# Encoder layer: gated short convolution, then gated feed-forward, with RMS norms

A Trainium2 kernel in Tile, and a series of changes to it. Each change is traced through the code, then its result is given.

The kernel treats 1024 prompt and 256 sample tokens as ten tiles of 128 rows and works in three phases, each with its own pool. Every product with a weight matrix runs on TensorE as three products of a high and a low F32R part; ScalarE writes the high part and VectorE the remainder in `split`. Weights follow the list `order`: after the first three, which come through `stage`, `ensure` loads them on the sync queue into two `raw` slots and splits them into the three-slot `ring` or into tiles named in `home`. Phase one forms the gated convolution into `z`; phase two projects, normalizes, stores `x1d` and transposes into `h2`; phase three accumulates the feed-forward product in `yacc` and stores the rows. The scheduler derives all semaphores and slot waits from the recorded accesses, and it may move ready work past work that waits for a slot.

## The inputs

The reference program's inputs, by name, type and shape:

~~~text
x_prompt: float32 [1, 1024, 1024]
x_sample: float32 [1, 256, 1024]
norms: float32 [1, 4, 1024]
conv_w_in: float32 [1, 1024, 3072]
conv_w: float32 [1, 3, 1024]
conv_w_out: float32 [1, 1024, 1024]
mlstm_w_in: float32 [0, 1024, 3104]
mlstm_b_gate: float32 [0, 32]
mlstm_norm: float32 [0, 1024]
mlstm_w_out: float32 [0, 1024, 1024]
ffn_w_in: float32 [1, 1024, 5632]
ffn_w_out: float32 [1, 2816, 1024]
~~~

## The kernel

This version passes the check below.

~~~python
from contextlib import ExitStack
import concourse.bass as bass
import concourse.tile as tile
from concourse import mybir
from concourse._compat import with_exitstack
from concourse.masks import make_identity
F32 = mybir.dt.float32
F32R = mybir.dt.float32r
AF = mybir.ActivationFunctionType
ALU = mybir.AluOpType
P = 128
D = 1024
KD = D // P
H = D // 2
SEQ_P, SEQ_S = 1024, 256
T = SEQ_P + SEQ_S
NT = T // P
F = 2816
KF = F // P
EPS = 1e-6
CH = [(0, 512), (512, 512), (1024, 256)]
GROUPS = [[2 * j, 2 * j + 1] for j in range(9)] + [[18, 19, 20, 21]]
@with_exitstack
def encoder_kernel(ctx: ExitStack, tc: tile.TileContext, xT, x, g0T, gB, cwT, w1, w2, w3, w4, out_p, out_s):
    nc = tc.nc
    PS = bass.MemoryType.PSUM
    const = ctx.enter_context(tc.tile_pool(name="const", bufs=1))
    tmp = ctx.enter_context(tc.tile_pool(name="tmp", bufs=3))
    raws = ctx.enter_context(tc.tile_pool(name="raws", bufs=2))
    ring = ctx.enter_context(tc.tile_pool(name="ring", bufs=3))
    big = ctx.enter_context(tc.tile_pool(name="big", bufs=1))
    ps = ctx.enter_context(tc.tile_pool(name="ps", bufs=8, space=PS))
    dram = ctx.enter_context(tc.tile_pool(name="dram", bufs=1, space=bass.MemoryType.DRAM))
    nhalf = const.tile([P, 4], F32, tag="nhalf", name="nhalf")
    nc.vector.memset(nhalf, -0.5)
    g0 = const.tile([P, KD], F32, tag="g0", name="g0")
    nc.scalar.dma_start(g0, g0T)
    warm = const.tile([P, 4], F32, tag="warm", name="warm")
    nc.scalar.activation(warm, nhalf, AF.Copy)
    cw = const.tile([P, 3, KD], F32, tag="cw", name="cw")
    ident = const.tile([P, P], F32, tag="ident", name="ident")
    make_identity(nc, ident)
    x1d = dram.tile([NT, P, D], F32, tag="x1d", name="x1d")
    def f32(ap):
        return ap.bitcast(F32)
    def split(hi, lo, src):
        nc.scalar.activation(hi, src, AF.Copy)
        nc.vector.tensor_tensor(out=lo, in0=src, in1=f32(hi), op=ALU.subtract)
    def new_ps(name):
        return ps.tile([P, 512], F32, tag="mm", name=name)
    order = []
    for d in range(KD):
        order += [("w1", s * KD + d) for s in (1, 2, 0)]
    order += [("w2", k) for k in range(KD)]
    for f in range(KF):
        order += [("w3", f), ("w3", KF + f)]
        for grp in GROUPS:
            if f == min(grp[-1] + 1, KF - 1):
                order += [("w4", k) for k in grp]
    pos = {key: i for i, key in enumerate(order)}
    srcs = {"w1": w1, "w2": w2, "w3": w3, "w4": w4}
    raw_tiles, w_tiles, home = {}, {}, {}
    state = {"raw": 0, "split": 0}
    def load_raw(i):
        kind, a = order[i]
        raw_tiles[i] = raws.tile([P, D], F32, tag="raw", name=f"raw{i}")
        nc.sync.dma_start(raw_tiles[i], srcs[kind][a])
    def ensure(i):
        i = min(i, len(order) - 1)
        while state["raw"] <= min(i + 1, len(order) - 1):
            load_raw(state["raw"])
            state["raw"] += 1
        while state["split"] <= i:
            s = state["split"]
            if order[s] in home:
                hi, lo = home[order[s]](s)
            else:
                hi = ring.tile([P, D], F32R, tag="wh", name=f"wh{s}")
                lo = ring.tile([P, D], F32R, tag="wl", name=f"wl{s}")
            split(hi, lo, raw_tiles.pop(s))
            w_tiles[s] = (hi, lo)
            state["split"] += 1
    def mm_feat(outs, wt, xs):
        hi, lo = wt
        for k in range(KD):
            sl = slice(k * P, (k + 1) * P)
            for j, (w, part) in enumerate(((hi, 0), (hi, 1), (lo, 0))):
                for o, c, n in outs:
                    nc.tensor.matmul(
                        o[:, :n], w[:, sl], xs(c, k, part),
                        start=k == 0 and j == 0, stop=k == KD - 1 and j == 2,
                    )
    def mm_tok(outs, xs, wts, wide=True):
        for k, (hi, lo) in enumerate(wts):
            for j, (part, w) in enumerate(((0, hi), (0, lo), (1, hi))):
                for h, o in enumerate(outs):
                    nc.tensor.matmul(
                        o, xs(k, part), w[:, h * H : (h + 1) * H] if wide else w,
                        start=k == 0 and j == 0, stop=k == len(wts) - 1 and j == 2,
                    )
            yield k
    def rstd(dst, sums, n):
        nc.vector.tensor_scalar(out=dst, in0=sums, scalar1=1.0 / D, scalar2=EPS, op0=ALU.mult, op1=ALU.add)
        nc.gpsimd.tensor_tensor(out=dst, in0=dst, in1=nhalf[:, :n], op=ALU.pow)
    def small(n, name):
        return tmp.tile([P, 4], F32, tag="small", name=name, bufs=8)[:, :n]
    def bigtile(c, part, dt, name):
        return big.tile([P, KD, CH[c][1]], dt, tag=f"b{part}{c}", name=name)
    z = {}
    with tc.tile_pool(name="ph1", bufs=1) as ph:
        ones = ph.tile([P, P], F32, tag="ones", name="ones")
        nc.vector.memset(ones, 1.0)
        UW = T + 4
        u = ph.tile([P, UW], F32, tag="u", name="u")
        for col in (0, SEQ_P + 1, SEQ_P + 2, UW - 1):
            nc.vector.memset(u[:, col : col + 1], 0.0)
        r1 = ph.tile([P, T], F32, tag="r1", name="r1")
        r2 = ph.tile([P, T], F32, tag="r2", name="r2")
        def u_off(t):
            return 1 + t if t < SEQ_P else 3 + t
        xts, h1 = [], []
        def load_x(c, k0, k1):
            t0, n = CH[c]
            if k0 == 0:
                xts.append(bigtile(c, "h", F32, f"xt{c}"))
            nc.sync.dma_start(xts[c][:, k0:k1], xT[k0:k1, :, t0 : t0 + n].rearrange("k p t -> p k t"))
        stage = bigtile(1, "l", F32, "stage")
        wd = w1.rearrange("(s d) p (k c) -> d k p s c", s=3, k=KD)
        for k in range(KD):
            load_x(0, k, k + 1)
            nc.sync.dma_start(stage[:, k, : 3 * P].rearrange("p (s c) -> p s c", s=3), wd[0, k])
        nc.sync.dma_start(cw, cwT)
        for i in range(3):
            w_tiles[i] = tuple(
                ring.tile([P, D], F32R, tag=f"w{part}", name=f"w{part}{i}") for part in "hl"
            )
        state["raw"] = state["split"] = 3
        def split_x(c, ks=range(KD)):
            n = CH[c][1]
            if ks[0] == 0:
                h1.append(
                    tuple(ph.tile([P, KD, n], F32R, tag=f"h{part}{c}", name=f"h{part}{c}") for part in "hl")
                )
            hh, hl = h1[c]
            for k in ks:
                s = g0[:, k : k + 1]
                nc.scalar.activation(hh[:, k], xts[c][:, k], AF.Copy, scale=s)
                nc.vector.scalar_tensor_tensor(
                    out=hl[:, k], in0=xts[c][:, k], scalar=s, in1=f32(hh[:, k]),
                    op0=ALU.mult, op1=ALU.subtract,
                )
        sums = {}
        def sumsq_x(c):
            n = CH[c][1]
            sq = bigtile(c, "l", F32, f"sq{c}")
            sums[c] = sq[:, 0]
            for k in range(KD):
                nc.scalar.activation(sq[:, k], xts[c][:, k], AF.Square)
                if k:
                    nc.vector.tensor_tensor(out=sq[:, 0], in0=sq[:, 0], in1=sq[:, k], op=ALU.add)
        dgs = {}
        def stats_a(c):
            q = CH[c][1] // P
            st = new_ps(f"st{c}")
            for i in range(q):
                nc.tensor.matmul(
                    st[:, i : i + 1], sums[c][:, i * P : (i + 1) * P], ones[:, 0:1], start=True, stop=True
                )
            r = small(q, f"rx{c}")
            rstd(r, st[:, :q], q)
            dg = tmp.tile([P, 512], F32, tag="tb", name=f"dg{c}")
            for i in range(q):
                nc.vector.tensor_scalar(
                    out=dg[:, i * P : (i + 1) * P], in0=ident, scalar1=r[:, i : i + 1], scalar2=None,
                    op0=ALU.mult,
                )
            dgs[c] = dg
        def stats_b(c):
            t0, n = CH[c]
            bc = new_ps(f"bc{c}")
            nc.tensor.matmul(bc[:, :n], ones, dgs[c][:, :n], start=True, stop=True)
            a = r1[:, t0 : t0 + n]
            nc.scalar.activation(a, bc[:, :n], AF.Copy)
            nc.scalar.activation(r2[:, t0 : t0 + n], bc[:, :n], AF.Square)
        hx = lambda c, k, part: h1[c][part][:, k, :]
        pt, tb, cs = {}, {}, {}
        def mm1(d, s, chunks):
            outs = []
            for c in chunks:
                pt[s, c] = new_ps(f"p{s}{d}_{c}")
                outs.append((pt[s, c], c, CH[c][1]))
            mm_feat(outs, w_tiles[pos["w1", s * KD + d]], hx)
        def evac_c(d, c):
            t0, n = CH[c]
            cs[c] = tmp.tile([P, 512], F32, tag="ta", name=f"cs{d}_{c}")
            nc.vector.tensor_tensor(
                out=cs[c][:, :n], in0=pt[1, c][:, :n], in1=r2[:, t0 : t0 + n], op=ALU.mult
            )
        def evac_v(d, c):
            t0, n = CH[c]
            uo = u_off(t0)
            nc.vector.tensor_tensor(
                out=u[:, uo : uo + n], in0=cs[c][:, :n], in1=pt[2, c][:, :n], op=ALU.mult
            )
        def conv(d, c):
            t0, n = CH[c]
            uo = u_off(t0) - 1
            tb[c] = tmp.tile([P, 512], F32, tag="tb", name=f"tb{d}_{c}")
            t = tb[c][:, :n]
            nc.scalar.activation(t, u[:, uo : uo + n], AF.Copy, scale=cw[:, 0, d : d + 1])
            for j in (1, 2):
                nc.vector.scalar_tensor_tensor(
                    out=t, in0=u[:, uo + j : uo + j + n], scalar=cw[:, j, d : d + 1], in1=t,
                    op0=ALU.mult, op1=ALU.add,
                )
            nc.vector.tensor_tensor(out=t, in0=t, in1=r1[:, t0 : t0 + n], op=ALU.mult)
        def evac_b(d, c):
            n = CH[c][1]
            if c not in z:
                z[c] = tuple(bigtile(c, part, F32R, f"z{part}{c}") for part in "hl")
            zt = tmp.tile([P, 512], F32, tag="ta", name=f"zt{d}_{c}")
            nc.vector.tensor_tensor(out=zt[:, :n], in0=tb[c][:, :n], in1=pt[0, c][:, :n], op=ALU.mult)
            split(z[c][0][:, d], z[c][1][:, d], zt[:, :n])
        for s in (1, 2, 0):
            pt[s, 0] = new_ps(f"p{s}0_0")
        for k in range(KD):
            split_x(0, [k])
            for i in range(3):
                hi, lo = w_tiles[i]
                sl = slice(k * P, (k + 1) * P)
                src = (1, 2, 0)[i] * P
                split(hi[:, sl], lo[:, sl], stage[:, k, src : src + P])
            for i, s in enumerate((1, 2, 0)):
                hi, lo = w_tiles[i]
                sl = slice(k * P, (k + 1) * P)
                for j, (w, part) in enumerate(((hi, 0), (hi, 1), (lo, 0))):
                    nc.tensor.matmul(
                        pt[s, 0], w[:, sl], hx(0, k, part),
                        start=k == 0 and j == 0, stop=k == KD - 1 and j == 2,
                    )
        load_x(1, 0, 4)
        load_x(1, 4, 8)
        load_x(2, 0, 8)
        split_x(1)
        sumsq_x(0)
        mm1(0, 1, [1])
        stats_a(0)
        split_x(2)
        mm1(0, 2, [1])
        stats_b(0)
        evac_c(0, 0)
        evac_v(0, 0)
        sumsq_x(1)
        mm1(0, 0, [1])
        stats_a(1)
        mm1(0, 1, [2])
        stats_b(1)
        evac_c(0, 1)
        evac_v(0, 1)
        sumsq_x(2)
        conv(0, 0)
        evac_b(0, 0)
        mm1(0, 2, [2])
        ensure(3)
        stats_a(2)
        mm1(0, 0, [2])
        stats_b(2)
        evac_c(0, 2)
        evac_v(0, 2)
        ensure(4)
        for c in (1, 2):
            conv(0, c)
            evac_b(0, c)
        for d in range(1, KD):
            for s in (1, 2, 0):
                ensure(pos["w1", s * KD + d] + 2)
                mm1(d, s, range(3))
                for c in range(3):
                    {1: evac_c, 2: evac_v, 0: evac_b}[s](d, c)
                if s == 2:
                    for c in range(3):
                        conv(d, c)
    h2 = {}
    with tc.tile_pool(name="ph2", bufs=1) as ph:
        for k in range(3, KD):
            home["w2", k] = lambda s: (
                ph.tile([P, D], F32R, tag=f"w2h{s}", name=f"w2h{s}"),
                ph.tile([P, D], F32R, tag=f"w2l{s}", name=f"w2l{s}"),
            )
        for key in (("w3", 0), ("w3", KF)):
            home[key] = lambda s: (
                ph.tile([P, D], F32R, tag=f"w3h{s}", name=f"w3h{s}"),
                ph.tile([P, D], F32R, tag=f"w3l{s}", name=f"w3l{s}"),
            )
        gb = []
        for i in (0, 1):
            gb.append(ph.tile([P, D], F32, tag=f"gb{i}", name=f"gb{i}"))
            nc.sync.dma_start(gb[i], gB[i].partition_broadcast(P))
        hts = {}
        def sumsq(parts, name):
            acc = small(2, name)
            for h, src in enumerate(parts):
                junk = tmp.tile([P, 512], F32, tag="ta", name=f"j_{name}_{h}")
                nc.scalar.activation(junk, src, AF.Square, accum_out=acc[:, h : h + 1])
            tot = small(1, name + "t")
            nc.vector.tensor_tensor(out=tot, in0=acc[:, 0:1], in1=acc[:, 1:2], op=ALU.add)
            rstd(tot, tot, 1)
            return tot
        def halves(ap):
            return [ap[:, :H], ap[:, H:]]
        def transposes(i):
            c = min(i // 4, 2)
            if c not in h2:
                h2[c] = tuple(bigtile(c, part, F32R, f"h2{part}{c}") for part in "hl")
            t0 = i * P - CH[c][0]
            for q in range(2):
                o = new_ps(f"tr{i}_{q}")
                for k in range(4):
                    nc.tensor.transpose(
                        o[:, k * P : (k + 1) * P], hts[i][:, (4 * q + k) * P : (4 * q + k + 1) * P], ident
                    )
                ov = o.rearrange("p (k t) -> p k t", k=4)
                split(
                    h2[c][0][:, 4 * q : 4 * q + 4, t0 : t0 + P],
                    h2[c][1][:, 4 * q : 4 * q + 4, t0 : t0 + P],
                    ov,
                )
        ensure(pos["w2", KD - 1])
        w2t = [w_tiles[pos["w2", k]] for k in range(KD)]
        mx = {}
        def mm2(*tiles):
            runs = []
            for i in tiles:
                mx[i] = [new_ps(f"mx{i}_{h}") for h in range(2)]
                c = min(i // 4, 2)
                t0 = i * P - CH[c][0]
                xs = lambda k, part, c=c, t0=t0: z[c][part][:, k, t0 : t0 + P]
                runs.append(mm_tok(mx[i], xs, w2t))
            for _ in zip(*runs):
                pass
        for i in range(NT):
            xt = ph.tile([P, D], F32, tag="xt", name=f"x{i}", bufs=2)
            nc.sync.dma_start(xt, x[i])
            if i == 0:
                mm2(0, 1)
            elif i > 1:
                mm2(i)
            o = mx.pop(i)
            r = sumsq(o, f"n1_{i}")
            x1 = ph.tile([P, D], F32, tag="x1", name=f"x1_{i}", bufs=2)
            for h in range(2):
                sl = slice(h * H, (h + 1) * H)
                nc.vector.scalar_tensor_tensor(
                    out=x1[:, sl], in0=o[h], scalar=r, in1=gb[0][:, sl], op0=ALU.mult, op1=ALU.mult
                )
            nc.vector.tensor_tensor(out=x1, in0=x1, in1=xt, op=ALU.add)
            nc.sync.dma_start(x1d[i], x1)
            r = sumsq(halves(x1), f"n2_{i}")
            hts[i] = ph.tile([P, D], F32, tag="ht", name=f"ht{i}", bufs=3)
            nc.vector.scalar_tensor_tensor(
                out=hts[i], in0=x1, scalar=r, in1=gb[1], op0=ALU.mult, op1=ALU.mult
            )
            if i > 1:
                transposes(i - 2)
            if i >= NT - 3:
                ensure(pos["w3", 0] + i - (NT - 3))
        xs2 = lambda c, k, part: h2[c][part][:, k, :]
        ig, iu = pos["w3", 0], pos["w3", KF]
        outs0 = {(s, c): new_ps(f"f0{s}_{c}") for s in (0, 1) for c in (0, 1)}
        mm_feat([(outs0[0, c], c, 512) for c in (0, 1)], w_tiles[ig], xs2)
        transposes(NT - 2)
        transposes(NT - 1)
        mm_feat([(outs0[1, c], c, 512) for c in (0, 1)], w_tiles[iu], xs2)
        for s in (0, 1):
            outs0[s, 2] = new_ps(f"f0{s}_2")
            mm_feat([(outs0[s, 2], 2, 256)], w_tiles[(ig, iu)[s]], xs2)
    with tc.tile_pool(name="ph3", bufs=1) as ph:
        yacc = [ph.tile([P, D], F32, tag=f"y{i}", name=f"y{i}") for i in range(NT)]
        acts = {}
        for k in range(KF - 2):
            home["w4", k] = lambda s: (
                ph.tile([P, D], F32R, tag="w4h", name=f"w4h{s}", bufs=2),
                ph.tile([P, D], F32R, tag="w4l", name=f"w4l{s}", bufs=2),
            )
        def act_evac(f, outs):
            ah = ph.tile([P, T], F32R, tag="ah", name=f"ah{f}", bufs=4)
            al = ph.tile([P, T], F32R, tag="al", name=f"al{f}", bufs=4)
            acts[f] = (ah, al)
            for c, (t0, n) in enumerate(CH):
                sl = tmp.tile([P, 512], F32, tag="ta", name=f"sl{f}_{c}")
                nc.scalar.activation(sl[:, :n], outs[0, c][:, :n], AF.Silu)
                a = tmp.tile([P, 512], F32, tag="tb", name=f"a{f}_{c}")
                nc.vector.tensor_tensor(out=a[:, :n], in0=sl[:, :n], in1=outs[1, c][:, :n], op=ALU.mult)
                split(ah[:, t0 : t0 + n], al[:, t0 : t0 + n], a[:, :n])
        def ffn_in(f):
            outs = {}
            for s in (0, 1):
                i = pos["w3", s * KF + f]
                ensure(i + 2)
                for c in range(3):
                    outs[s, c] = new_ps(f"f{f}{s}_{c}")
                mm_feat([(outs[s, c], c, CH[c][1]) for c in range(3)], w_tiles[i], xs2)
            act_evac(f, outs)
        def ffn_out(grp):
            last = grp[-1] == KF - 1
            ensure(pos["w4", grp[-1]] + 2)
            wts = [w_tiles[pos["w4", k]] for k in grp]
            if last:
                load_last()
            for i in range(NT):
                y = yacc[i]
                xs = lambda k, part: acts[grp[k]][part][:, i * P : (i + 1) * P]
                if last and i == NT - 1:
                    finish(i - 1)
                    finish_end(i, xs, wts)
                    break
                o = [new_ps(f"o{grp[0]}_{i}_{h}") for h in range(2)]
                for _ in mm_tok(o, xs, wts):
                    pass
                for h in range(2):
                    sl = slice(h * H, (h + 1) * H)
                    if grp[0] == 0:
                        nc.scalar.activation(y[:, sl], o[h], AF.Copy)
                    else:
                        nc.vector.tensor_tensor(out=y[:, sl], in0=y[:, sl], in1=o[h], op=ALU.add)
                if last and i:
                    finish(i - 1)
        tail = {}
        def load_last():
            parts = []
            for c, part in ((0, "h"), (0, "l"), (1, "h")):
                t = bigtile(c, part, F32, f"last{part}{c}").rearrange("p k t -> p (k t)")
                parts += [t[:, j * D : (j + 1) * D] for j in range(4)]
            tail["g3"] = parts[0]
            nc.sync.dma_start(parts[0], gB[2].partition_broadcast(P))
            for i in range(NT):
                tail[i] = parts[1 + i]
                nc.sync.dma_start(tail[i], x1d[i])
            tail["yg"] = parts[1 + NT]
        def out_row(i):
            return out_p[i] if i < SEQ_P // P else out_s[i - SEQ_P // P]
        def finish(i):
            y, g3, xr = yacc[i], tail["g3"], tail[i]
            r = sumsq(halves(y), f"n3_{i}")
            nc.vector.scalar_tensor_tensor(out=y, in0=y, scalar=r, in1=g3, op0=ALU.mult, op1=ALU.mult)
            nc.vector.tensor_tensor(out=y, in0=y, in1=xr, op=ALU.add)
            nc.sync.dma_start(out_row(i), y)
        def finish_end(i, xs, wts):
            y, g3, xr, yg = yacc[i], tail["g3"], tail[i], tail["yg"]
            blocks = [slice(0, H), slice(H, H + H // 2), slice(H + H // 2, D)]
            acc = small(4, "n3e")
            for b, sl in enumerate(blocks):
                o = new_ps(f"oe{b}")[:, : sl.stop - sl.start]
                for _ in mm_tok([o], xs, [[w[:, sl] for w in hl] for hl in wts], wide=False):
                    pass
                nc.vector.tensor_tensor(out=y[:, sl], in0=y[:, sl], in1=o, op=ALU.add)
                junk = tmp.tile([P, 512], F32, tag="ta", name=f"je{b}")
                nc.scalar.activation(
                    junk[:, : sl.stop - sl.start], y[:, sl], AF.Square, accum_out=acc[:, b : b + 1]
                )
                if b == 1:
                    part = small(1, "n3p")
                    nc.vector.tensor_tensor(out=part, in0=acc[:, 0:1], in1=acc[:, 1:2], op=ALU.add)
                    nc.vector.tensor_scalar(
                        out=part, in0=part, scalar1=1.0 / D, scalar2=EPS, op0=ALU.mult, op1=ALU.add
                    )
                nc.vector.tensor_tensor(out=yg[:, sl], in0=y[:, sl], in1=g3[:, sl], op=ALU.mult)
            r = small(1, "n3r")
            nc.vector.tensor_scalar(
                out=r, in0=acc[:, 2:3], scalar1=1.0 / D, scalar2=part, op0=ALU.mult, op1=ALU.add
            )
            nc.gpsimd.tensor_tensor(out=r, in0=r, in1=nhalf[:, :1], op=ALU.pow)
            for b, sl in enumerate(blocks):
                nc.vector.scalar_tensor_tensor(
                    out=y[:, sl], in0=yg[:, sl], scalar=r, in1=xr[:, sl], op0=ALU.mult, op1=ALU.add
                )
                (nc.sync if b != 1 else nc.scalar).dma_start(out_row(i)[:, sl], y[:, sl])
        act_evac(0, outs0)
        for f in range(1, KF):
            ffn_in(f)
            for grp in GROUPS:
                if f == min(grp[-1] + 1, KF - 1):
                    ffn_out(grp)
def kernel(
    x_prompt, x_sample, norms, conv_w_in, conv_w, conv_w_out,
    mlstm_w_in, mlstm_b_gate, mlstm_norm, mlstm_w_out, ffn_w_in, ffn_w_out,
):
    import numpy as np
    import concourse.bacc as bacc
    from concourse.bass_utils import run_bass_kernel_spmd
    a = np.ascontiguousarray
    def tiled(w, nm):
        return a(np.asarray(w).reshape(KD, P, nm, P).transpose(2, 1, 0, 3).reshape(nm, P, D))
    x = np.concatenate([np.asarray(x_prompt)[0], np.asarray(x_sample)[0]], axis=0)
    nr = np.asarray(norms)[0]
    ins = {
        "xT": a(x.T.reshape(KD, P, T)),
        "x": a(x.reshape(NT, P, D)),
        "g0T": a(nr[0].reshape(KD, P).T),
        "gB": a(nr[1:4]),
        "cwT": a(np.asarray(conv_w)[0].reshape(3, KD, P).transpose(2, 0, 1)),
        "w1": tiled(conv_w_in[0], 3 * KD),
        "w2": a(np.asarray(conv_w_out)[0].reshape(KD, P, D)),
        "w3": tiled(ffn_w_in[0], 2 * KF),
        "w4": a(np.asarray(ffn_w_out)[0].reshape(KF, P, D)),
    }
    outs = {"out_p": (SEQ_P // P, P, D), "out_s": (SEQ_S // P, P, D)}
    nc = bacc.Bacc("TRN2", target_bir_lowering=False, num_devices=1, dynamic_dma_scratch_size=1024)
    args = [nc.dram_tensor(k, v.shape, F32, kind="ExternalInput").ap() for k, v in ins.items()]
    args += [nc.dram_tensor(k, s, F32, kind="ExternalOutput").ap() for k, s in outs.items()]
    with tile.TileContext(nc) as tc:
        encoder_kernel(tc, *args)
    r = run_bass_kernel_spmd(nc, [ins], core_ids=[0])
    got = r.results[0]
    return (
        got["out_p"].reshape(1, SEQ_P, D),
        got["out_s"].reshape(1, SEQ_S, D),
    )
~~~

## The check

Each version is built for the chip and then run in the instruction-level simulator with its race detector on. The run must end, and the outputs must be finite and agree with the reference within bounds. A version can fail by a data race (a PSUM bank conflict among them), a semaphore race, a deadlock, NaN or inf, wrong values, a read of memory that it has not written, or a refusal by the build. The simulator fills memory that was never written with NaN and refuses most reads of bytes that still belong to an earlier tile. Tile gives a tile its slot at its first write; tiles of one tag take their slots in the order in which the code first writes them, while other ready work may be reordered; a deadlock over slots is found when the kernel is built.

## Change 1, to the kernel above

~~~diff
--- before.py
+++ after.py
@@ -99,11 +99,22 @@
                         start=k == 0 and j == 0, stop=k == len(wts) - 1 and j == 2,
                     )
             yield k
-    def rstd(dst, sums, n):
-        nc.vector.tensor_scalar(out=dst, in0=sums, scalar1=1.0 / D, scalar2=EPS, op0=ALU.mult, op1=ALU.add)
+    def rstd(dst, sums, n, pin=lambda ins: ins):
+        pin(nc.vector.tensor_scalar(out=dst, in0=sums, scalar1=1.0 / D, scalar2=EPS, op0=ALU.mult, op1=ALU.add))
         nc.gpsimd.tensor_tensor(out=dst, in0=dst, in1=nhalf[:, :n], op=ALU.pow)
     def small(n, name):
         return tmp.tile([P, 4], F32, tag="small", name=name, bufs=8)[:, :n]
+    def sumsq(parts, name, pin=lambda ins: ins):
+        acc = small(2, name)
+        for h, src in enumerate(parts):
+            junk = tmp.tile([P, 512], F32, tag="ta", name=f"j_{name}_{h}")
+            nc.scalar.activation(junk, src, AF.Square, accum_out=acc[:, h : h + 1])
+        tot = small(1, name + "t")
+        pin(nc.vector.tensor_tensor(out=tot, in0=acc[:, 0:1], in1=acc[:, 1:2], op=ALU.add))
+        rstd(tot, tot, 1, pin)
+        return tot
+    def halves(ap):
+        return [ap[:, :H], ap[:, H:]]
     def bigtile(c, part, dt, name):
         return big.tile([P, KD, CH[c][1]], dt, tag=f"b{part}{c}", name=name)
     z = {}
@@ -297,17 +308,6 @@
             gb.append(ph.tile([P, D], F32, tag=f"gb{i}", name=f"gb{i}"))
             nc.sync.dma_start(gb[i], gB[i].partition_broadcast(P))
         hts = {}
-        def sumsq(parts, name):
-            acc = small(2, name)
-            for h, src in enumerate(parts):
-                junk = tmp.tile([P, 512], F32, tag="ta", name=f"j_{name}_{h}")
-                nc.scalar.activation(junk, src, AF.Square, accum_out=acc[:, h : h + 1])
-            tot = small(1, name + "t")
-            nc.vector.tensor_tensor(out=tot, in0=acc[:, 0:1], in1=acc[:, 1:2], op=ALU.add)
-            rstd(tot, tot, 1)
-            return tot
-        def halves(ap):
-            return [ap[:, :H], ap[:, H:]]
         def transposes(i):
             c = min(i // 4, 2)
             if c not in h2:
@@ -411,7 +411,6 @@
                 y = yacc[i]
                 xs = lambda k, part: acts[grp[k]][part][:, i * P : (i + 1) * P]
                 if last and i == NT - 1:
-                    finish(i - 1)
                     finish_end(i, xs, wts)
                     break
                 o = [new_ps(f"o{grp[0]}_{i}_{h}") for h in range(2)]
@@ -422,9 +421,13 @@
                     if grp[0] == 0:
                         nc.scalar.activation(y[:, sl], o[h], AF.Copy)
                     else:
-                        nc.vector.tensor_tensor(out=y[:, sl], in0=y[:, sl], in1=o[h], op=ALU.add)
-                if last and i:
-                    finish(i - 1)
+                        add = nc.vector.tensor_tensor(out=y[:, sl], in0=y[:, sl], in1=o[h], op=ALU.add)
+                        if last:
+                            pin(add)
+                if last:
+                    if i:
+                        finish(i - 1)
+                    stats(i)
         tail = {}
         def load_last():
             parts = []
@@ -439,12 +442,24 @@
             tail["yg"] = parts[1 + NT]
         def out_row(i):
             return out_p[i] if i < SEQ_P // P else out_s[i - SEQ_P // P]
+        pin = tc.keep_in_program_order
+        def stats(i):
+            tail["r", i] = sumsq(halves(yacc[i]), f"n3_{i}", pin)
+        def scale_y(i, sl):
+            y = yacc[i][:, sl]
+            pin(
+                nc.vector.scalar_tensor_tensor(
+                    out=y, in0=y, scalar=tail["r", i], in1=tail["g3"][:, sl], op0=ALU.mult, op1=ALU.mult
+                )
+            )
+        def add_x(engine, i, sl):
+            y = yacc[i][:, sl]
+            pin(engine.tensor_tensor(out=y, in0=y, in1=tail[i][:, sl], op=ALU.add))
+            nc.sync.dma_start(out_row(i)[:, sl], y)
         def finish(i):
-            y, g3, xr = yacc[i], tail["g3"], tail[i]
-            r = sumsq(halves(y), f"n3_{i}")
-            nc.vector.scalar_tensor_tensor(out=y, in0=y, scalar=r, in1=g3, op0=ALU.mult, op1=ALU.mult)
-            nc.vector.tensor_tensor(out=y, in0=y, in1=xr, op=ALU.add)
-            nc.sync.dma_start(out_row(i), y)
+            every = slice(0, D)
+            scale_y(i, every)
+            add_x(nc.vector, i, every)
         def finish_end(i, xs, wts):
             y, g3, xr, yg = yacc[i], tail["g3"], tail[i], tail["yg"]
             blocks = [slice(0, H), slice(H, H + H // 2), slice(H + H // 2, D)]
@@ -508,7 +523,7 @@
     nc = bacc.Bacc("TRN2", target_bir_lowering=False, num_devices=1, dynamic_dma_scratch_size=1024)
     args = [nc.dram_tensor(k, v.shape, F32, kind="ExternalInput").ap() for k, v in ins.items()]
     args += [nc.dram_tensor(k, s, F32, kind="ExternalOutput").ap() for k, s in outs.items()]
-    with tile.TileContext(nc) as tc:
+    with tile.TileContext(nc, linearize=True) as tc:
         encoder_kernel(tc, *args)
     r = run_bass_kernel_spmd(nc, [ins], core_ids=[0])
     got = r.results[0]
~~~

This change hoists `sumsq` and `halves`, splits `finish` into `stats`, `scale_y` and `add_x`, pins several tail instructions, drops the `finish(i - 1)` call before `finish_end`, and sets `linearize=True`. Two things are to be checked: whether every row of `out_p` and `out_s` is written by `finish` or `finish_end`, and whether each `raw` load in `ensure` can get its slot in linearized order.

`NT` is 10, and the last group's loop leaves by `break` after `finish_end(i, xs, wts)` at `i` = 9. For `i` = 1 to 8 it calls `finish(i - 1)`, which covers rows 0 to 7; `finish_end` stores row 9. `stats(8)` computes a scale that nothing consumes, so row 8, which is `out_s[0]`, has no store. That fault needs a run to show, and the build comes first.

The last `ensure` of the `w1` loops is `ensure(25)`. It leaves `state["raw"]` at 27 and `state["split"]` at 26, so `("w2", 2)` is loaded and unsplit. `ensure(pos["w2", KD - 1])` is `ensure(31)`: its first `while` writes six loads before its second writes any split.

The load of `("w2", 3)` takes the second of two `raw` slots. The load of `("w2", 4)` needs one, and both are released only by `split(hi, lo, raw_tiles.pop(s))`, which stands later. In linearized order no split may pass that load, so each waits for the other and the build deadlocks.

Verdict: it deadlocks.

Result: the version deadlocked.

~~~text
DeadlockException: Deadlock detected!
Tile raw28_2571 (needed by I-2572, InstDMACopy from kernel.py::67) is waiting for a slot of tag 'raw' of pool 'raws' (bufs=2); all of that tag's slots are held by raw26_2468, raw27_2569.
If the tiles on a line above must be live at the same time, raise bufs= for their tag or give some of them another tag.
  line 526, in kernel: with tile.TileContext(nc, linearize=True) as tc:
~~~

## Change 2, to the kernel above

~~~diff
--- before.py
+++ after.py
@@ -508,7 +508,7 @@
     nc = bacc.Bacc("TRN2", target_bir_lowering=False, num_devices=1, dynamic_dma_scratch_size=1024)
     args = [nc.dram_tensor(k, v.shape, F32, kind="ExternalInput").ap() for k, v in ins.items()]
     args += [nc.dram_tensor(k, s, F32, kind="ExternalOutput").ap() for k, s in outs.items()]
-    with tile.TileContext(nc) as tc:
+    with tile.TileContext(nc, linearize=True) as tc:
         encoder_kernel(tc, *args)
     r = run_bass_kernel_spmd(nc, [ins], core_ids=[0])
     got = r.results[0]
~~~

This change passes `linearize=True` to `tile.TileContext` and leaves the body of `encoder_kernel` as it was. Two things are to be checked: whether every load that `ensure` issues into the two `raw` slots finds a slot released by a `split` that precedes it in linearized order, and whether the `wh` and `wl` tiles of `ring` are released by matmuls that precede their next writers.

In the `w1` loops `ensure(pos["w1", s * KD + d] + 2)` advances one position per call, so each call writes one load and then one split, and a slot is free for each load. The last of them, `ensure(25)`, leaves `state["raw"]` at 27 and `state["split"]` at 26: `("w2", 2)` is loaded and unsplit. `ensure(pos["w2", KD - 1])` then has target 31, and its first `while` writes six loads before any split. `("w2", 3)` takes the second `raw` slot. `("w2", 4)` finds none, and the splits that would release one stand behind it in an order that may not change. The circle is closed and the build deadlocks.

The `ring` holds up to there: the tile for position p + 2 takes the slot of p - 1, whose matmuls the preceding `mm1` has already written.

A second circle lies further on: `transposes(0)` at `i` = 2 writes `h2[0]` into the single `bh0` slot, while `mm2(3)` has still to read `z[0]` there. `ensure(31)` stands before it and is met first.

Verdict: it deadlocks.

Result: the version deadlocked.

~~~text
DeadlockException: Deadlock detected!
Tile raw28_2571 (needed by I-2572, InstDMACopy from kernel.py::67) is waiting for a slot of tag 'raw' of pool 'raws' (bufs=2); all of that tag's slots are held by raw26_2468, raw27_2569.
If the tiles on a line above must be live at the same time, raise bufs= for their tag or give some of them another tag.
  line 511, in kernel: with tile.TileContext(nc, linearize=True) as tc:
~~~

## Change 3, to the kernel above

~~~diff
--- before.py
+++ after.py
@@ -90,12 +90,12 @@
                         o[:, :n], w[:, sl], xs(c, k, part),
                         start=k == 0 and j == 0, stop=k == KD - 1 and j == 2,
                     )
-    def mm_tok(outs, xs, wts, wide=True):
+    def mm_tok(outs, xs, wts):
         for k, (hi, lo) in enumerate(wts):
             for j, (part, w) in enumerate(((0, hi), (0, lo), (1, hi))):
                 for h, o in enumerate(outs):
                     nc.tensor.matmul(
-                        o, xs(k, part), w[:, h * H : (h + 1) * H] if wide else w,
+                        o, xs(k, part), w[:, h * H : (h + 1) * H],
                         start=k == 0 and j == 0, stop=k == len(wts) - 1 and j == 2,
                     )
             yield k
@@ -258,8 +258,6 @@
         evac_c(0, 1)
         evac_v(0, 1)
         sumsq_x(2)
-        conv(0, 0)
-        evac_b(0, 0)
         mm1(0, 2, [2])
         ensure(3)
         stats_a(2)
@@ -286,11 +284,6 @@
             home["w2", k] = lambda s: (
                 ph.tile([P, D], F32R, tag=f"w2h{s}", name=f"w2h{s}"),
                 ph.tile([P, D], F32R, tag=f"w2l{s}", name=f"w2l{s}"),
-            )
-        for key in (("w3", 0), ("w3", KF)):
-            home[key] = lambda s: (
-                ph.tile([P, D], F32R, tag=f"w3h{s}", name=f"w3h{s}"),
-                ph.tile([P, D], F32R, tag=f"w3l{s}", name=f"w3l{s}"),
             )
         gb = []
         for i in (0, 1):
@@ -362,8 +355,8 @@
             )
             if i > 1:
                 transposes(i - 2)
-            if i >= NT - 3:
-                ensure(pos["w3", 0] + i - (NT - 3))
+            if i == NT - 1:
+                ensure(pos["w3", KF] + 1)
         xs2 = lambda c, k, part: h2[c][part][:, k, :]
         ig, iu = pos["w3", 0], pos["w3", KF]
         outs0 = {(s, c): new_ps(f"f0{s}_{c}") for s in (0, 1) for c in (0, 1)}
@@ -406,75 +399,44 @@
             ensure(pos["w4", grp[-1]] + 2)
             wts = [w_tiles[pos["w4", k]] for k in grp]
             if last:
-                load_last()
+                g3 = raws.tile([P, D], F32, tag="raw", name="g3")
+                nc.sync.dma_start(g3, gB[2].partition_broadcast(P))
             for i in range(NT):
                 y = yacc[i]
+                end = last and i == NT - 1
                 xs = lambda k, part: acts[grp[k]][part][:, i * P : (i + 1) * P]
-                if last and i == NT - 1:
-                    finish(i - 1)
-                    finish_end(i, xs, wts)
-                    break
                 o = [new_ps(f"o{grp[0]}_{i}_{h}") for h in range(2)]
-                for _ in mm_tok(o, xs, wts):
-                    pass
+                if end:
+                    for h in range(2):
+                        for _ in mm_tok([o[h]], xs, [[w[:, h * H : (h + 1) * H] for w in hl] for hl in wts]):
+                            pass
+                else:
+                    for _ in mm_tok(o, xs, wts):
+                        pass
                 for h in range(2):
                     sl = slice(h * H, (h + 1) * H)
                     if grp[0] == 0:
                         nc.scalar.activation(y[:, sl], o[h], AF.Copy)
                     else:
                         nc.vector.tensor_tensor(out=y[:, sl], in0=y[:, sl], in1=o[h], op=ALU.add)
-                if last and i:
-                    finish(i - 1)
-        tail = {}
-        def load_last():
-            parts = []
-            for c, part in ((0, "h"), (0, "l"), (1, "h")):
-                t = bigtile(c, part, F32, f"last{part}{c}").rearrange("p k t -> p (k t)")
-                parts += [t[:, j * D : (j + 1) * D] for j in range(4)]
-            tail["g3"] = parts[0]
-            nc.sync.dma_start(parts[0], gB[2].partition_broadcast(P))
-            for i in range(NT):
-                tail[i] = parts[1 + i]
-                nc.sync.dma_start(tail[i], x1d[i])
-            tail["yg"] = parts[1 + NT]
-        def out_row(i):
-            return out_p[i] if i < SEQ_P // P else out_s[i - SEQ_P // P]
-        def finish(i):
-            y, g3, xr = yacc[i], tail["g3"], tail[i]
+                if last:
+                    if i:
+                        finish(i - 1, g3)
+                    if end:
+                        finish(i, g3)
+        def finish(i, g3):
+            y = yacc[i]
             r = sumsq(halves(y), f"n3_{i}")
-            nc.vector.scalar_tensor_tensor(out=y, in0=y, scalar=r, in1=g3, op0=ALU.mult, op1=ALU.mult)
-            nc.vector.tensor_tensor(out=y, in0=y, in1=xr, op=ALU.add)
-            nc.sync.dma_start(out_row(i), y)
-        def finish_end(i, xs, wts):
-            y, g3, xr, yg = yacc[i], tail["g3"], tail[i], tail["yg"]
-            blocks = [slice(0, H), slice(H, H + H // 2), slice(H + H // 2, D)]
-            acc = small(4, "n3e")
-            for b, sl in enumerate(blocks):
-                o = new_ps(f"oe{b}")[:, : sl.stop - sl.start]
-                for _ in mm_tok([o], xs, [[w[:, sl] for w in hl] for hl in wts], wide=False):
-                    pass
-                nc.vector.tensor_tensor(out=y[:, sl], in0=y[:, sl], in1=o, op=ALU.add)
-                junk = tmp.tile([P, 512], F32, tag="ta", name=f"je{b}")
-                nc.scalar.activation(
-                    junk[:, : sl.stop - sl.start], y[:, sl], AF.Square, accum_out=acc[:, b : b + 1]
-                )
-                if b == 1:
-                    part = small(1, "n3p")
-                    nc.vector.tensor_tensor(out=part, in0=acc[:, 0:1], in1=acc[:, 1:2], op=ALU.add)
-                    nc.vector.tensor_scalar(
-                        out=part, in0=part, scalar1=1.0 / D, scalar2=EPS, op0=ALU.mult, op1=ALU.add
-                    )
-                nc.vector.tensor_tensor(out=yg[:, sl], in0=y[:, sl], in1=g3[:, sl], op=ALU.mult)
-            r = small(1, "n3r")
-            nc.vector.tensor_scalar(
-                out=r, in0=acc[:, 2:3], scalar1=1.0 / D, scalar2=part, op0=ALU.mult, op1=ALU.add
-            )
-            nc.gpsimd.tensor_tensor(out=r, in0=r, in1=nhalf[:, :1], op=ALU.pow)
-            for b, sl in enumerate(blocks):
+            xr = raws.tile([P, D], F32, tag="raw", name=f"xr{i}")
+            nc.sync.dma_start(xr, x1d[i])
+            dst = out_p[i] if i < SEQ_P // P else out_s[i - SEQ_P // P]
+            for h in range(2):
+                sl = slice(h * H, (h + 1) * H)
                 nc.vector.scalar_tensor_tensor(
-                    out=y[:, sl], in0=yg[:, sl], scalar=r, in1=xr[:, sl], op0=ALU.mult, op1=ALU.add
-                )
-                (nc.sync if b != 1 else nc.scalar).dma_start(out_row(i)[:, sl], y[:, sl])
+                    out=y[:, sl], in0=y[:, sl], scalar=r, in1=g3[:, sl], op0=ALU.mult, op1=ALU.mult
+                )
+                nc.vector.tensor_tensor(out=y[:, sl], in0=y[:, sl], in1=xr[:, sl], op=ALU.add)
+                nc.sync.dma_start(dst[:, sl], y[:, sl])
         act_evac(0, outs0)
         for f in range(1, KF):
             ffn_in(f)
~~~

This change simplifies `mm_tok` and the tail, puts `g3` and `xr` in `raws`, sends the first `w3` tiles through `ring`, and removes `conv(0, 0)` and `evac_b(0, 0)`. Two things are to be checked: whether `g3` and the successive `xr` tiles can share the two `raw` slots, and whether every column block of `z[0]` is written before `mm2` reads it.

In the last group `ensure` is clamped to the last of 98 positions, so every raw tile has its split written before `g3`. `g3` keeps one `raw` slot until `finish(9, g3)`, and each `xr` takes the other. The load of the next `xr` waits for the two adds that read the present one, and those adds need `yacc` and `g3`, never a later `xr`. The two slots suffice.

Column block `d` of `z[c]` is written only by `evac_b(d, c)`, through `split(z[c][0][:, d], z[c][1][:, d], zt[:, :n])`. For `d` = 0 the calls left are those under `for c in (1, 2):`. For `c` = 0 the loop `for d in range(1, KD)` writes blocks 1 to 7, and block 0 has no writer.

The high tile of `z[0]` has tag `bh0` with one slot, which `xts[0]` held before it. Block 0 still holds those bytes. The first matmul of `mm2(0, 1)` has `k` = 0 and part 0 and reads `z[0][0][:, 0, 0:128]`, so the read is refused. A chip would multiply leftover input values.

Verdict: it reads memory that it has not written, or goes out of bounds.

Result: the version read memory that it had not written, or went out of bounds.

~~~text
RuntimeError: Attempt to read data for sbuf tensor zh0_864 (id: 73) accessed memory that's potentially conflicting with
  - xt0_101 (line 108, id: 16)
~~~

## Change 4, to the kernel above

~~~diff
--- before.py
+++ after.py
@@ -90,12 +90,12 @@
                         o[:, :n], w[:, sl], xs(c, k, part),
                         start=k == 0 and j == 0, stop=k == KD - 1 and j == 2,
                     )
-    def mm_tok(outs, xs, wts, wide=True):
+    def mm_tok(outs, xs, wts):
         for k, (hi, lo) in enumerate(wts):
             for j, (part, w) in enumerate(((0, hi), (0, lo), (1, hi))):
                 for h, o in enumerate(outs):
                     nc.tensor.matmul(
-                        o, xs(k, part), w[:, h * H : (h + 1) * H] if wide else w,
+                        o, xs(k, part), w[:, h * H : (h + 1) * H],
                         start=k == 0 and j == 0, stop=k == len(wts) - 1 and j == 2,
                     )
             yield k
@@ -287,11 +287,6 @@
                 ph.tile([P, D], F32R, tag=f"w2h{s}", name=f"w2h{s}"),
                 ph.tile([P, D], F32R, tag=f"w2l{s}", name=f"w2l{s}"),
             )
-        for key in (("w3", 0), ("w3", KF)):
-            home[key] = lambda s: (
-                ph.tile([P, D], F32R, tag=f"w3h{s}", name=f"w3h{s}"),
-                ph.tile([P, D], F32R, tag=f"w3l{s}", name=f"w3l{s}"),
-            )
         gb = []
         for i in (0, 1):
             gb.append(ph.tile([P, D], F32, tag=f"gb{i}", name=f"gb{i}"))
@@ -362,8 +357,8 @@
             )
             if i > 1:
                 transposes(i - 2)
-            if i >= NT - 3:
-                ensure(pos["w3", 0] + i - (NT - 3))
+            if i == NT - 1:
+                ensure(pos["w3", KF] + 1)
         xs2 = lambda c, k, part: h2[c][part][:, k, :]
         ig, iu = pos["w3", 0], pos["w3", KF]
         outs0 = {(s, c): new_ps(f"f0{s}_{c}") for s in (0, 1) for c in (0, 1)}
@@ -406,75 +401,44 @@
             ensure(pos["w4", grp[-1]] + 2)
             wts = [w_tiles[pos["w4", k]] for k in grp]
             if last:
-                load_last()
+                g3 = raws.tile([P, D], F32, tag="raw", name="g3")
+                nc.sync.dma_start(g3, gB[2].partition_broadcast(P))
             for i in range(NT):
                 y = yacc[i]
+                end = last and i == NT - 1
                 xs = lambda k, part: acts[grp[k]][part][:, i * P : (i + 1) * P]
-                if last and i == NT - 1:
-                    finish(i - 1)
-                    finish_end(i, xs, wts)
-                    break
                 o = [new_ps(f"o{grp[0]}_{i}_{h}") for h in range(2)]
-                for _ in mm_tok(o, xs, wts):
-                    pass
+                if end:
+                    for h in range(2):
+                        for _ in mm_tok([o[h]], xs, [[w[:, h * H : (h + 1) * H] for w in hl] for hl in wts]):
+                            pass
+                else:
+                    for _ in mm_tok(o, xs, wts):
+                        pass
                 for h in range(2):
                     sl = slice(h * H, (h + 1) * H)
                     if grp[0] == 0:
                         nc.scalar.activation(y[:, sl], o[h], AF.Copy)
                     else:
                         nc.vector.tensor_tensor(out=y[:, sl], in0=y[:, sl], in1=o[h], op=ALU.add)
-                if last and i:
-                    finish(i - 1)
-        tail = {}
-        def load_last():
-            parts = []
-            for c, part in ((0, "h"), (0, "l"), (1, "h")):
-                t = bigtile(c, part, F32, f"last{part}{c}").rearrange("p k t -> p (k t)")
-                parts += [t[:, j * D : (j + 1) * D] for j in range(4)]
-            tail["g3"] = parts[0]
-            nc.sync.dma_start(parts[0], gB[2].partition_broadcast(P))
-            for i in range(NT):
-                tail[i] = parts[1 + i]
-                nc.sync.dma_start(tail[i], x1d[i])
-            tail["yg"] = parts[1 + NT]
-        def out_row(i):
-            return out_p[i] if i < SEQ_P // P else out_s[i - SEQ_P // P]
-        def finish(i):
-            y, g3, xr = yacc[i], tail["g3"], tail[i]
+                if last:
+                    if i:
+                        finish(i - 1, g3)
+                    if end:
+                        finish(i, g3)
+        def finish(i, g3):
+            y = yacc[i]
             r = sumsq(halves(y), f"n3_{i}")
-            nc.vector.scalar_tensor_tensor(out=y, in0=y, scalar=r, in1=g3, op0=ALU.mult, op1=ALU.mult)
-            nc.vector.tensor_tensor(out=y, in0=y, in1=xr, op=ALU.add)
-            nc.sync.dma_start(out_row(i), y)
-        def finish_end(i, xs, wts):
-            y, g3, xr, yg = yacc[i], tail["g3"], tail[i], tail["yg"]
-            blocks = [slice(0, H), slice(H, H + H // 2), slice(H + H // 2, D)]
-            acc = small(4, "n3e")
-            for b, sl in enumerate(blocks):
-                o = new_ps(f"oe{b}")[:, : sl.stop - sl.start]
-                for _ in mm_tok([o], xs, [[w[:, sl] for w in hl] for hl in wts], wide=False):
-                    pass
-                nc.vector.tensor_tensor(out=y[:, sl], in0=y[:, sl], in1=o, op=ALU.add)
-                junk = tmp.tile([P, 512], F32, tag="ta", name=f"je{b}")
-                nc.scalar.activation(
-                    junk[:, : sl.stop - sl.start], y[:, sl], AF.Square, accum_out=acc[:, b : b + 1]
-                )
-                if b == 1:
-                    part = small(1, "n3p")
-                    nc.vector.tensor_tensor(out=part, in0=acc[:, 0:1], in1=acc[:, 1:2], op=ALU.add)
-                    nc.vector.tensor_scalar(
-                        out=part, in0=part, scalar1=1.0 / D, scalar2=EPS, op0=ALU.mult, op1=ALU.add
-                    )
-                nc.vector.tensor_tensor(out=yg[:, sl], in0=y[:, sl], in1=g3[:, sl], op=ALU.mult)
-            r = small(1, "n3r")
-            nc.vector.tensor_scalar(
-                out=r, in0=acc[:, 2:3], scalar1=1.0 / D, scalar2=part, op0=ALU.mult, op1=ALU.add
-            )
-            nc.gpsimd.tensor_tensor(out=r, in0=r, in1=nhalf[:, :1], op=ALU.pow)
-            for b, sl in enumerate(blocks):
+            xr = raws.tile([P, D], F32, tag="raw", name=f"xr{i}")
+            nc.sync.dma_start(xr, x1d[i])
+            dst = out_p[i] if i < SEQ_P // P else out_s[i - SEQ_P // P]
+            for h in range(2):
+                sl = slice(h * H, (h + 1) * H)
                 nc.vector.scalar_tensor_tensor(
-                    out=y[:, sl], in0=yg[:, sl], scalar=r, in1=xr[:, sl], op0=ALU.mult, op1=ALU.add
-                )
-                (nc.sync if b != 1 else nc.scalar).dma_start(out_row(i)[:, sl], y[:, sl])
+                    out=y[:, sl], in0=y[:, sl], scalar=r, in1=g3[:, sl], op0=ALU.mult, op1=ALU.mult
+                )
+                nc.vector.tensor_tensor(out=y[:, sl], in0=y[:, sl], in1=xr[:, sl], op=ALU.add)
+                nc.sync.dma_start(dst[:, sl], y[:, sl])
         act_evac(0, outs0)
         for f in range(1, KF):
             ffn_in(f)
~~~

This change simplifies `mm_tok` and the tail, loads `g3` and each `xr` into `raws`, and sends the first two `w3` tiles through `ring` with one later `ensure`. Two things are to be checked: whether `g3` and the successive `xr` tiles can share the two `raw` slots, and whether the `w2` tiles in `ring` are released before the `w3` tiles need their slots.

In the last group `ensure(pos["w4", grp[-1]] + 2)` is clamped to position 97, the end of `order`, so every raw tile has its split written before `g3`. `g3` keeps one of the two `raw` slots until `finish(9, g3)`; `xr` for rows 0 to 9 pass through the other. Each new `xr` load waits for the two adds that read the previous one, and those adds depend on `yacc`, `r` and `g3` but on no later `xr`. The sharing has no circle, and `i` = 1 to 9 plus `end` finish all ten rows.

`home` names `("w2", 3)` to `("w2", 7)`, so the three `ring` slots hold `("w2", 0)` to `("w2", 2)`. `ensure(pos["w3", KF] + 1)` is `ensure(34)` and needs slots for positions 32, 33 and 34. The last readers of the old tiles are the matmuls of `mm2(9)`, written earlier in the same iteration and independent of `w3`.

Position 34's load stands before the split of 32, but that split reads a tile already loaded by `ensure(31)`, so the scheduler can run it first and release the slot.

Verdict: it passes the check.

Result: the version passed the check.

## Change 5, on top of change 4

~~~diff
--- before.py
+++ after.py
@@ -357,8 +357,8 @@
             )
             if i > 1:
                 transposes(i - 2)
-            if i == NT - 1:
-                ensure(pos["w3", KF] + 1)
+            if i >= NT - 3:
+                ensure(pos["w3", 0] + i - (NT - 3))
         xs2 = lambda c, k, part: h2[c][part][:, k, :]
         ig, iu = pos["w3", 0], pos["w3", KF]
         outs0 = {(s, c): new_ps(f"f0{s}_{c}") for s in (0, 1) for c in (0, 1)}
~~~

This change replaces the single `ensure` at the last token tile with one `ensure` in each of the last three iterations, one weight further each time. Two things are to be checked: whether the `w3` tiles can wait for `ring` slots that later `mm2` calls still read without a cycle, and whether `w_tiles` holds the entries `ig` and `iu` before `mm_feat` uses them.

The new calls are `ensure(32)`, `ensure(33)` and `ensure(34)` at `i` = 7, 8 and 9. `home` covers only `("w2", 3)` to `("w2", 7)`, so these three weights take the `ring` slots of `("w2", 0)` to `("w2", 2)`. `w2t` is read up to `mm2(9)`, so the split of position 32 waits for matmuls written after it. Those matmuls need `z`, `w2t` and `mm` slots; the slots come back through `sumsq`, the scaling into `x1` and the splits into `h2`, which use `tmp`, `ph` and `big`. None needs a `w3` tile, a `ring` slot or a `raw` slot. In `raws` only the loads of positions 34 and 35 queue behind the waiting splits. Ready work may pass them, so the wait runs one way.

`ensure` enters `w_tiles[s]` as it writes each split. `ig` is 32, entered at `i` = 7, and `iu` is 33, entered at `i` = 8; both precede `mm_feat`. Position 34 takes the third slot. The first tile to reuse slot 32 is position 35, in `ffn_in(1)`, after every `mm_feat` on `w_tiles[ig]`.

Verdict: it passes the check.

Result: the version passed the check.
